# A change to a kernel

A Trainium2 kernel in Tile. Each change is traced through the code before it is run; then its result is given, and at the end why.

## The inputs

From the reference program:

~~~python
D_MODEL = 1024
BATCH = 1
SEQ = 2048
DEPTH = 1
CTX_LEN = 256
GRID_W = 64
N_HEADS = 8
HEAD_DIM = 64
D_ATT = N_HEADS * HEAD_DIM
WIN_ROWS_MAX = 8
WIN_COLS = 16
D_CONV = 512
CONV_WIDTH = 31
N_GROUPS = 4
EXPERTS_PER_GROUP = 8
N_EXPERTS = N_GROUPS * EXPERTS_PER_GROUP
TOP_K_IN_GROUP = 2
D_EXPERT = 512
MOE_BLOCK = 128
NORM_EPS = 1e-6
NEG_INF = -1e30
Q0 = 0
K0 = Q0 + D_ATT
V0 = K0 + D_ATT
GLU0 = V0 + D_ATT
GA0 = GLU0 + 2 * D_CONV
GB0 = GA0 + D_MODEL
D_IN = GB0 + D_MODEL
kernel_name = "hybrid_natten_conformer_hmoe_dit"
_drawn_inputs = setup_inputs
def setup_inputs(seed: int = 0) -> dict:
    key = jax.random.key(seed)
    ks = jax.random.split(key, 25)
    L, D = DEPTH, D_MODEL
    def nrm(k, shape, s):
        return jax.random.normal(k, shape, jnp.float32) * s
    return {
        "x": nrm(ks[0], (BATCH, SEQ, D), 1.0),
        "c": nrm(ks[1], (BATCH, D), 1.0),
        "ctx": nrm(ks[2], (BATCH, CTX_LEN, D), 1.0),
        "c_ctx": nrm(ks[3], (D,), 1.0),
        "w_mod": nrm(ks[4], (L, D, 6 * D), 0.5 * D ** -0.5),
        "b_mod": nrm(ks[5], (L, 6 * D), 0.01),
        "norm_mix": 1.0 + nrm(ks[6], (L, D), 0.02),
        "w_in": nrm(ks[7], (L, D, D_IN), D ** -0.5),
        "rpb": nrm(ks[8], (L, N_HEADS, 2 * WIN_ROWS_MAX - 1, 2 * WIN_COLS - 1), 0.1),
        "w_att_out": nrm(ks[9], (L, D_ATT, D), D_ATT ** -0.5),
        "conv_w": nrm(ks[10], (L, CONV_WIDTH, D_CONV), CONV_WIDTH ** -0.5),
        "conv_b": nrm(ks[11], (L, D_CONV), 0.01),
        "conv_ln_g": 1.0 + nrm(ks[12], (L, D_CONV), 0.02),
        "conv_ln_b": nrm(ks[13], (L, D_CONV), 0.01),
        "w_conv_out": nrm(ks[14], (L, D_CONV, D), D_CONV ** -0.5),
        "w_o": nrm(ks[15], (L, D, D), D ** -0.5),
        "norm_ffn": 1.0 + nrm(ks[16], (L, D), 0.02),
        "w_router_group": nrm(ks[17], (L, D, N_GROUPS), D ** -0.5),
        "b_router_group": nrm(ks[18], (L, N_GROUPS), 0.01),
        "w_router_expert": nrm(ks[19], (L, D, N_EXPERTS), D ** -0.5),
        "b_router_expert": nrm(ks[20], (L, N_EXPERTS), 0.01),
        "w_exp_gate": nrm(ks[21], (L, N_EXPERTS, D, D_EXPERT), D ** -0.5),
        "w_exp_up": nrm(ks[22], (L, N_EXPERTS, D, D_EXPERT), D ** -0.5),
        "w_exp_down": nrm(ks[23], (L, N_EXPERTS, D_EXPERT, D), D_EXPERT ** -0.5),
        "final_norm": 1.0 + nrm(ks[24], (D,), 0.02),
    }
def setup_inputs(seed=0):
    import zlib
    import numpy as np
    out = dict(_drawn_inputs(seed))
    spreads = {}
    factors = {'ctx': 3.399,
     'b_mod': 5.087,
     'norm_mix': 8.0,
     'rpb': 8.0,
     'conv_b': 8.0,
     'conv_ln_g': 8.0,
     'conv_ln_b': 8.0,
     'norm_ffn': 4.938,
     'b_router_group': 8.0,
     'b_router_expert': 8.0,
     'final_norm': 2.852}
    for name, (base, spread) in spreads.items():
        noise = np.random.default_rng([zlib.crc32(name.encode()), seed]).standard_normal(out[name].shape)
        drawn = base * np.exp(spread * noise) if base else spread * noise
        out[name] = __import__('jax').numpy.asarray(drawn.astype(out[name].dtype))
    for name, factor in factors.items():
        out[name] = (out[name] * factor).astype(out[name].dtype)
    return out
~~~

## The kernel

This version passes the check below. Parts that the changes do not touch are left out, as marked.

~~~python
from contextlib import ExitStack
import concourse.bass as bass
import concourse.tile as tile
from concourse import mybir
F32 = mybir.dt.float32
F32R = mybir.dt.float32r
BF16 = mybir.dt.bfloat16
I32 = mybir.dt.int32
AF = mybir.ActivationFunctionType
OP = mybir.AluOpType
AX = mybir.AxisListType
PSUM = bass.MemoryType.PSUM
DRAM = bass.MemoryType.DRAM
S, D, CTX = 2048, 1024, 256
H, HD = 8, 64
NE, DE = 32, 512
NCH, CW = 4, 512
CT, NT = 256, 2
# ... lines 19 to 25 stand in the diff
WR = (0, 4, 12, 20)
WC = (0, 8, 24, 32)
SKL = 23 * 64 + 8 * 64
TAPS = 31
PAD = 128
EPS = 1e-6
BIG = 1e30
def _f(ap):
    return ap.bitcast(F32)
class Net:
    def __init__(self, ctx, tc, I, out, scratch):
        self.ctx, self.tc, self.nc = ctx, tc, tc.nc
        self.I, self.out, self.scratch = I, out, scratch
        nc = tc.nc
        self.V, self.A, self.P, self.T, self.SY = nc.vector, nc.scalar, nc.gpsimd, nc.tensor, nc.sync
    def split(self, hi, lo, src):
        self.A.activation(out=hi, in_=src, func=AF.Copy)
        self.V.tensor_tensor(out=lo, in0=src, in1=_f(hi), op=OP.subtract)
    def rstd(self, pool, ss, n, scale, rows=128):
        V = self.V
        a = pool.tile([128, n], F32, name="rs_a")[:rows]
        V.tensor_scalar(out=a, in0=ss, scalar1=scale, scalar2=EPS, op0=OP.mult, op1=OP.add)
        r = pool.tile([128, n], F32, name="rs_r")[:rows]
        self.A.activation(out=r, in_=a, func=AF.Sqrt)
        y = pool.tile([128, n], F32, name="rs_y")[:rows]
        V.reciprocal(out=y, in_=r)
        V.tensor_tensor(out=r, in0=y, in1=y, op=OP.mult)
        V.tensor_tensor(out=r, in0=r, in1=a, op=OP.mult)
        V.tensor_scalar(out=r, in0=r, scalar1=-0.5, scalar2=1.5, op0=OP.mult, op1=OP.add)
        V.tensor_tensor(out=y, in0=y, in1=r, op=OP.mult)
        return y
    def rstd_v(self, tiles, ss, scale):
        V = self.V
        a, t, y = tiles
        V.tensor_scalar(out=a, in0=ss, scalar1=scale, scalar2=EPS, op0=OP.mult, op1=OP.add)
        V.tensor_scalar(out=t.bitcast(I32), in0=a.bitcast(I32), scalar1=1, scalar2=None, op0=OP.arith_shift_right)
        V.tensor_scalar(out=y.bitcast(I32), in0=t.bitcast(I32), scalar1=-1, scalar2=0x5F3759DF, op0=OP.mult, op1=OP.add)
        V.tensor_scalar(out=a, in0=a, scalar1=-0.5, scalar2=None, op0=OP.mult)
        for _ in range(3):
            V.tensor_tensor(out=t, in0=y, in1=y, op=OP.mult)
            V.tensor_tensor(out=t, in0=t, in1=a, op=OP.mult)
            V.scalar_tensor_tensor(out=y, in0=t, scalar=1.5, in1=y, op0=OP.add, op1=OP.mult)
        return y
    def constants(self):
        ctx, tc, V, P, SY, I = self.ctx, self.tc, self.V, self.P, self.SY, self.I
        cp = self.cp = ctx.enter_context(tc.tile_pool(name="const", bufs=1))
        diff = cp.tile([128, 128], F32, name="diff")
        P.iota(diff, pattern=[[1, 128]], base=0, channel_multiplier=-1, allow_small_or_imprecise_dtypes=True)
        self.ident = cp.tile([128, 128], F32, name="ident")
        V.tensor_scalar(out=self.ident, in0=diff, scalar1=0.0, scalar2=None, op0=OP.is_equal)
        self.tri = cp.tile([128, 128], BF16, name="tri")
        V.tensor_scalar(out=self.tri, in0=diff, scalar1=0.0, scalar2=None, op0=OP.is_gt)
        self.ones = cp.tile([128, 128], BF16, name="ones")
        V.memset(self.ones, 1.0)
        self.mod = cp.tile([128, 48], F32, name="mod")
        self.modc = cp.tile([128, 16], F32, name="modc")
        self.small = {}
        for n, w in (("norm_mix", 8), ("norm_ffn", 8), ("conv_b", 4), ("conv_ln_g", 4), ("conv_ln_b", 4),
                     ("b_mod", 48)):
            t = cp.tile([128, w], F32, name=n)
            self.nc.scalar.dma_start(out=t, in_=I[n])
            self.small[n] = t
        t = cp.tile([128, 4, TAPS], F32, name="conv_w")
        self.nc.scalar.dma_start(out=t, in_=I["conv_w"])
        self.small["conv_w"] = t
    def mod_first(self, pool, pp, tp, between):
        V, A, P, T, SY, I = self.V, self.A, self.P, self.T, self.SY, self.I
        sl = pool.tile([128, 8, 2], F32, name="sl")
        SY.dma_start(out=sl, in_=I["cc_t"])
        A.activation(out=sl, in_=sl, func=AF.Silu)
# ... lines 96 to 99 left out
        for half in range(2):
# ... lines 101 to 113 left out
            A.activation(out=m[:, 2 * half, :], in_=q[0], func=AF.Copy)
# ... lines 115 to 120 left out
    def stage_a(self, wcp):
        ctx, tc, nc = self.ctx, self.tc, self.nc
        V, A, P, T, SY, I = self.V, self.A, self.P, self.T, self.SY, self.I
        sc = self.scratch
        self.q_s = sc("q_s", [2, 4, 128, S], F32)
# ... lines 126 to 128 left out
        self.ga_s = sc("ga_s", [8, 128, S], F32)
        self.gb_s = sc("gb_s", [8, 128, S], F32)
        self.y_s = sc("y_s", [4, 128, S], F32)
# ... lines 132 to 138 left out
        xp = sx.enter_context(tc.tile_pool(name="x", bufs=2, side="right"))
# ... lines 140 to 143 left out
        def load_w(m, stage=None):
# ... lines 145 to 148 left out
            A.activation(out=h, in_=f, func=AF.Copy)
            P.tensor_tensor(out=l, in0=f, in1=_f(h), op=OP.subtract)
            return h, l
        def scale_chunk(xs):
            for t in range(0, len(xs), 2):
                ss = xp.tile([128, 2], F32, name="ss", bufs=4)
                for i in range(2):
                    j = jkp.tile([128, D], F32, name="junk")
                    A.activation(out=j, in_=xs[t + i], func=AF.Square, accum_out=ss[:, i:i + 1])
                r = self.rstd(xp, ss, 2, 1.0 / D)
                for i in range(2):
                    V.tensor_scalar(out=xs[t + i], in0=xs[t + i], scalar1=r[:, i:i + 1], scalar2=None, op0=OP.mult)
        wp = st.enter_context(tc.tile_pool(name="w", bufs=2))
        with tc.tile_pool(name="mod", bufs=1) as mp:
# ... lines 163 to 175 left out
        def ab(key, m):
            bm = small["b_mod"]
            a = self.cp.tile([128, 8], F32, name="a1" + key)
            b = self.cp.tile([128, 8], F32, name="b1" + key)
# ... lines 180 to 183 left out
        def load_chunk(c, q=P):
            src, nt = (I["x"], 4) if c < NCH else (I["ctx"], 2)
            base = c * 4 if c < NCH else 0
            xs = [xp.tile([128, D], F32, name="xt", bufs=XB) for _ in range(nt)]
            for t, x in enumerate(xs):
                q.dma_start(out=x, in_=src[(base + t) * 128:(base + t + 1) * 128, :])
            return xs
        def norm_chunk(c, loaded):
            xs, nt = loaded, len(loaded)
            a1, b1 = AB["x" if c < NCH else "c"]
            w = nt * 128
            def step(k):
                p = tpp.tile([128, CW], F32, name="tp")
                for t in range(nt):
                    T.transpose(p[:, t * 128:(t + 1) * 128], xs[t][:, k * 128:(k + 1) * 128], ident)
                f = xp.tile([128, CW], F32, name="hf")
                A.activation(out=f[:, :w], in_=p[:, :w], func=AF.Identity, scale=a1[:, k:k + 1], bias=b1[:, k:k + 1])
# ... lines 201 to 213 left out
        def do_qk(dst, i, w, c, scale, aside=()):
# ... lines 215 to 217 left out
            if scale == 1.0:
                self.split(h[:, :n], l[:, :n], p)
            else:
                A.activation(out=h[:, :n], in_=p, func=AF.Copy, scale=scale)
                V.scalar_tensor_tensor(out=l[:, :n], in0=p, scalar=scale, in1=_f(h[:, :n]), op0=OP.mult, op1=OP.subtract)
# ... lines 223 to 225 left out
                rows = lambda x: _f(x).rearrange("p (r j c) -> p r j c", r=8, j=4)
                A.activation(out=blocks(hb), in_=rows(h), func=AF.Copy)
                P.tensor_copy(out=blocks(lb), in_=rows(l))
                h, l = hb, lb
            f = (lambda t: t) if scale != 1.0 else _f
            SY.dma_start(out=dst[0, i, :, c * CW:c * CW + n], in_=f(h[:, :n]))
            SY.dma_start(out=dst[1, i, :, c * CW:c * CW + n], in_=f(l[:, :n]))
        def do_v(i, w, c):
            p, n = project(w, c)
            nt = n // 128
            f = xp.tile([128, CW], F32, name="hf")
            A.activation(out=f[:, :n], in_=p, func=AF.Copy)
            q = tpp.tile([128, CW], F32, name="tp")
            for t in range(nt):
                T.transpose(q[:, t * 128:(t + 1) * 128], f[:, t * 128:(t + 1) * 128], ident)
            o = xp.tile([128, 4, 2, 128], F32R, name="vs")
            q4 = q.rearrange("p (t h d) -> p t h d", t=4, h=2)[:, :nt]
            self.split(o[:, :nt, :, 0:64], o[:, :nt, :, 64:128], q4)
            for hh in range(2):
                SY.dma_start(out=self.v_s[2 * i + hh, c * CW:c * CW + n, :].rearrange("(t p) d -> p t d", p=128),
                             in_=_f(o[:, :nt, hh, :]))
# ... lines 247 to 251 left out
        def conv_block(i, u):
            acc = up.tile([128, S], F32, name="cacc")
            cw = small["conv_w"]
            def tap(t):
                if t == 0:
                    V.tensor_scalar(out=acc, in0=u[:, 0:S], scalar1=cw[:, i, 0:1], scalar2=small["conv_b"][:, i:i + 1],
                                    op0=OP.mult, op1=OP.add)
                else:
                    V.scalar_tensor_tensor(out=acc, in0=u[:, t:t + S], scalar=cw[:, i, t:t + 1], in1=acc,
# ... lines 261 to 297 left out
        xp = s3.enter_context(tc.tile_pool(name="v", bufs=2, side="right"))
# ... lines 299 to 310 left out
        for i in range(4):
            u = up.tile([128, S + 30], F32, name="u")
            V.memset(u[:, 0:15], 0.0)
            V.memset(u[:, S + 15:S + 30], 0.0)
# ... lines 315 to 323 left out
        def windows(h, j):
            t = self.v_s[h, 0:S].rearrange("(m r c) d -> r c m d", m=8, r=4, c=64)
# ... lines 326 to 353 left out
    def conv_norm(self, p, tp):
        V, A, T, SY = self.V, self.A, self.T, self.SY
        ident, small = self.ident, self.small
        z_s = self.z_s = self.scratch("z_s", [4, 128, S], F32)
        steps = []
        def chunk(c):
# ... lines 360 to 374 left out
            def norm():
                mv = X["mv"]
                r = self.rstd(p, mv[:, :, 1], 4, 1.0)
# ... lines 378 to 381 left out
            def swish(i):
# ... lines 383 to 386 left out
                A.activation(out=z, in_=q, func=AF.Silu, scale=small["conv_ln_g"][:, i:i + 1],
                             bias=small["conv_ln_b"][:, i:i + 1])
                SY.dma_start(out=z_s[i, :, cs], in_=z)
            steps.append(load)
            steps.extend([lambda t=t: stats(t) for t in range(4)])
            steps.append(norm)
            steps.extend([lambda i=i: swish(i) for i in range(4)])
        for c in range(NCH):
            chunk(c)
        return steps
    def conv_weights(self, p):
        A, P, SY, I = self.A, self.P, self.SY, self.I
        self.w_conv = []
        raw = self.conv_raw = lambda: p.tile([128, 4, CT], F32, name="raw", bufs=2)
        for k in range(4):
# ... lines 402 to 406 left out
            A.activation(out=h, in_=f, func=AF.Copy)
# ... lines 408 to 411 left out
    def conv_parts(self, p, f):
        zh = p.tile([128, 4, CT], F32R, name="zh")
        zl = p.tile([128, 4, CT], F32R, name="zl")
        self.A.activation(out=zh, in_=f, func=AF.Copy)
        self.P.tensor_tensor(out=zl, in0=f, in1=_f(zh), op=OP.subtract)
# ... lines 417 to 421 left out
    def stage_conv(self, between):
        tc = self.tc
        V, A, P, T, SY = self.V, self.A, self.P, self.T, self.SY
        self.ycg_s = self.scratch("ycg_s", [8, 128, S], F32)
        NC = S // CT
# ... lines 427 to 459 left out
    def bias_source(self, p):
        V, SY, I = self.V, self.SY, self.I
# ... lines 462 to 467 left out
        V.tensor_scalar(out=t[:, 16:47], in0=r, scalar1=-1.0, scalar2=None, op0=OP.mult)
# ... lines 469 to 481 left out
    def attention_start(self, hp, kp):
        V, P, SY = self.V, self.P, self.SY
        pi = kp.tile([128, 1], I32, name="pi")
        P.iota(pi, pattern=[[0, 1]], base=0, channel_multiplier=1)
        ri = kp.tile([128, 1], I32, name="ri")
        V.tensor_scalar(out=ri, in0=pi, scalar1=4, scalar2=None, op0=OP.arith_shift_right)
        rq = kp.tile([128, 1], F32, name="rq")
        V.tensor_copy(out=rq, in_=ri)
        cq = kp.tile([128, 1], F32, name="cq")
        V.tensor_copy(out=cq, in_=pi)
        V.scalar_tensor_tensor(out=cq, in0=rq, scalar=-16.0, in1=cq, op0=OP.mult, op1=OP.add)
        it = kp.tile([128, 32], F32, name="it")
        P.iota(it, pattern=[[1, 32]], base=0, channel_multiplier=0, allow_small_or_imprecise_dtypes=True)
# ... lines 495 to 519 left out
        rows = (12, 16, 12)
        tables = [[kp.tile([128, 8 + n, 32], F32, name=f"W{x}{k}") for k, n in enumerate(rows)] for x in range(2)]
# ... lines 522 to 530 left out
        def bias(h, c):
# ... lines 532 to 534 left out
            for k, r0 in enumerate((4, 0, 0)):
                n = rows[k]
                P.tensor_tensor(out=t[k][:, 8:8 + n, :], in0=w[:, r0:r0 + n, :],
                                in1=rm[k][:, :, None].to_broadcast([128, n, 32]), op=OP.add)
            HS[h, "W", c] = t
        def queries(h):
            b, r = h // 2, (h % 2) * 64
            q = HS[h, "q"] = hp.tile([128, S], F32R, name="q")
            for a in range(2):
                P.dma_start(out=q[a * 64:(a + 1) * 64], in_=self.q_s[0, b, r:r + 64, :])
        def queries_low(h):
            b, r = h // 2, (h % 2) * 64
            q = QL[h] = hp.tile([128, S], F32R, name="ql")
# ... lines 548 to 557 left out
        def values_ctx(h):
            v = HS[h, "vc"] = hp.tile([128, 2, 128], F32R, name="vc")
            P.dma_start(out=v, in_=self.v_s[h, S:SK, :].rearrange("(t p) d -> p t d", p=128))
        self.at = HS, QL, Ps, PTs, (load_bias, bias, queries, queries_low, keys, values, values_ctx), it
# ... lines 562 to 568 left out
    def stage_attention(self, ap):
        tc = self.tc
        V, A, P, T, SY, I = self.V, self.A, self.P, self.T, self.SY, self.I
        ident = self.ident
        HS, QL, Ps, PTs, (load_bias, bias, queries, queries_low, keys, values, values_ctx), it = self.at
        att = self.att = ap.tile([128, 4, S], F32, name="att")
        grid = lambda t: t.rearrange("p (r c) -> p r c", c=64)
        with ExitStack() as st:
            wp = st.enter_context(tc.tile_pool(name="aw", bufs=2))
            sp = st.enter_context(tc.tile_pool(name="as", bufs=2, space=PSUM))
            tp = st.enter_context(tc.tile_pool(name="at", bufs=3, space=PSUM))
            both = st.enter_context(tc.tile_pool(name="ao", bufs=1, space=PSUM)).tile([128, 2, 256], F32, name="o")
# ... lines 581 to 584 left out
            def qk(n):
# ... lines 586 to 593 left out
                win = lambda t: grid(t[:, 0:S])[:, WR[i]:WR[i] + nr, WC[j]:WC[j] + 32]
                for o, kk in ((s[:, 0, 256:512], k[:, S:SK]), (s[:, 1, 0:nr * 32], win(k))):
                    T.matmul(o, at(q), kk, start=True, stop=False)
                    T.matmul(o, at(ql), kk, start=False, stop=True)
                mc = wp.tile([128, 1], F32, name="mc", bufs=4)
                sb = wp.tile([128, 768], F32, name="sb", bufs=2)
                t = HS[h, "W", kind[j]][kind[i]]
                V.tensor_tensor_reduce(out=sb[:, 0:w], in0=s.rearrange("p a b -> p (a b)")[:, 256:256 + w],
                                       in1=t.rearrange("p a b -> p (a b)"), scale=1.0, scalar=BIG, op0=OP.add, op1=OP.min,
                                       accum_out=mc)
                return w, sb, mc
            def probs(n, x):
                w, sb, mc = x
                p = Ps[n % 3].rearrange("p a b -> p (a b)")
                A.activation(out=p[:, 0:w], in_=sb[:, 0:w], func=AF.Exp, scale=-1.0, bias=mc,
# ... lines 609 to 611 left out
            def trans(n):
# ... lines 613 to 616 left out
                for blocks, x0 in GROUPS[i]:
                    m = len(blocks)
                    t = tp.tile([128, 4, 128], F32, name="t")
                    for x, b in enumerate(blocks):
                        T.transpose(t[:, x, :], p[:, b, :], ident)
                    self.split(th[:, x0:x0 + m, cols], tl[:, x0:x0 + m, cols], t[:, :m, :])
            def pv(g):
# ... lines 624 to 626 left out
                tiles = [vc[:, 0], vc[:, 1]] + [v[:, 3 * y + m] for m in range(5)]
                o = both[:, y]
                def part(a, b):
                    for x in range(a, b):
                        last = x == 6
                        if not last:
                            T.matmul(o, tiles[x], th[:, x, :], start=(x == 0), stop=False)
                        T.matmul(o[0:64], tiles[x][:, 0:64], tl[:, x, :], start=False, stop=False)
                        if last:
                            T.matmul(o, tiles[x], th[:, x, :], start=False, stop=True)
                def out():
                    r = (h % 2) * 64
                    w = wp.tile([64, 2, 256], F32, name="ot")
                    for x in range(2):
                        A.activation(out=w[:, x], in_=o[64 * x:64 * x + 64], func=AF.Copy)
# ... lines 642 to 644 left out
                return [lambda: part(0, 3), lambda: part(3, 7), out]
            def normalise(b, j):
                rd = wp.tile([128, 4, 2], F32, name="rd")
                rx = wp.tile([128, 4, 2, 64], F32, name="rx")
                def spread():
                    for x in range(2):
                        V.reciprocal(out=rd[:, :, x], in_=den[2 * b + x][:, 4 * j:4 * j + 4])
                    A.activation(out=rx, in_=rd[:, :, :, None].to_broadcast([128, 4, 2, 64]), func=AF.Copy)
                def scale():
                    t = tp.tile([128, 4, 128], F32, name="t")
                    for x in range(4):
                        T.transpose(t[:, x, :], rx[:, x].rearrange("p a b -> p (a b)"), ident)
                    z = grid(att[:, b, :])[:, :, 16 * j:16 * j + 16]
                    V.tensor_tensor(out=z, in0=z, in1=t.rearrange("p a (r c) -> p (a r) c", c=16), op=OP.mult)
                return [spread, lambda: None, lambda: None, scale]
# ... lines 660 to 689 left out
            steps = []
# ... lines 691 to 693 left out
            for n in range(-2, N + 2):
# ... lines 695 to 704 left out
                elif n >= 3:
# ... lines 706 to 709 left out
                    if g % 2:
                        if h % 2:
                            steps += normalise(h // 2, j)
                        if g // 2 + 2 < 4 * H:
                            values((g // 2 + 2) // 4, (g // 2 + 2) % 4)
                if steps:
                    steps.pop(0)()
                if n in (26, 56, 86, 116):
                    load_out(len(self.w_att))
            for f in steps:
                f()
    def mod_rest(self, p, jkp):
        V, A, SY, I = self.V, self.A, self.SY, self.I
        mod, small = self.mod, self.small
        self.rows = self.scratch("rows", [4, D], F32)
        scb = p.tile([128, D], F32, name="scb2", bufs=1)
        SY.dma_start(out=scb, in_=I["cc"][0:1, :].to_broadcast([128, D]))
        A.activation(out=scb, in_=scb, func=AF.Silu)
# ... lines 728 to 733 left out
        def finish():
            V.tensor_tensor(out=mod[:, 16:48], in0=mod[:, 16:48], in1=small["b_mod"][:, 16:48], op=OP.add)
            v4 = p.tile([128, 4, 8], F32, name="v4", bufs=1)
            V.tensor_copy(out=v4[:, 0], in_=mod[:, 16:24])
            V.scalar_tensor_tensor(out=v4[:, 1], in0=mod[:, 32:40], scalar=1.0, in1=small["norm_ffn"], op0=OP.add,
                                   op1=OP.mult)
            V.tensor_copy(out=v4[:, 2], in_=mod[:, 24:32])
            V.tensor_copy(out=v4[:, 3], in_=mod[:, 40:48])
            SY.dma_start(out=self.rows.rearrange("r (k p) -> p r k", p=128), in_=v4)
        return [lambda j=j: dot(j) for j in range(16, 48)] + [finish]
    def stage_out(self, merging):
        ctx, tc, nc = self.ctx, self.tc, self.nc
        V, A, P, T, SY, I = self.V, self.A, self.P, self.T, self.SY, self.I
        sc, ident, att = self.scratch, self.ident, self.att
        self.acc_s = sc("acc_s", [S + 128, D], F32)
        self.h2_s = sc("h2_s", [S + 128, D], F32)
        self.tab_s = sc("tab_s", [S * NE, 2], F32)
        cp = self.cp
        base = self.base = cp.tile([128, NE], F32, name="base")
        V.memset(base, 0.0)
        with ExitStack() as st:
            wp = st.enter_context(tc.tile_pool(name="ow", bufs=1))
            p = st.enter_context(tc.tile_pool(name="ot", bufs=2))
            rp = st.enter_context(tc.tile_pool(name="rt", bufs=2))
# ... lines 758 to 762 left out
            def load_o(k):
                h = wp.tile([128, D], F32R, name=f"woh{k}")
                l = wp.tile([128, D], F32R, name=f"wol{k}")
                f = rows[k // 2] if k in (1, 3) else p.tile([128, D], F32, name="xo", bufs=2)
                SY.dma_start(out=f, in_=I["w_o"][:, k, :])
                (V if k in G1_V else P).tensor_tensor(out=f, in0=f, in1=g1r, op=OP.mult)
                A.activation(out=h, in_=f, func=AF.Copy)
# ... lines 770 to 784 left out
            def tables():
                it = wp.tile([128, NE, 2], F32, name="it")
                V.memset(it, 0.0)
                P.iota(it[:, :, 0], pattern=[[0, NE]], base=S, channel_multiplier=1, allow_small_or_imprecise_dtypes=True)
                SY.dma_start(out=self.tab_s.rearrange("(b p e) c -> p b (e c)", p=128, e=NE),
                             in_=it.rearrange("p e c -> p (e c)")[:, None, :].to_broadcast([128, S // 128, 2 * NE]))
                z = p.tile([128, D], F32, name="xn", bufs=2)
                V.memset(z, 0.0)
                SY.dma_start(out=self.acc_s[S:, :], in_=z)
                SY.dma_start(out=self.h2_s[S:, :], in_=z)
# ... lines 795 to 811 left out
            def products(m, ahl, ks, q=None):
                ah, al = ahl
                if q is None:
# ... lines 815 to 830 left out
            def out_half(t, half, mhl, x):
                mh, ml = mhl
                ts, hs = slice(t * 128, (t + 1) * 128), slice(half * CW, (half + 1) * CW)
                q = pp.tile([128, CW], F32, name="pp")
                for k in range(8):
                    T.matmul(q, mh[:, k, ts], wo[k][0][:, hs], start=(k == 0), stop=False)
                    T.matmul(q, mh[:, k, ts], wo[k][1][:, hs], start=False, stop=False)
                    T.matmul(q, ml[:, k, ts], wo[k][0][:, hs], start=False, stop=(k == 7))
                V.tensor_tensor(out=x[:, hs], in0=q, in1=x[:, hs], op=OP.add)
            def tokens_out(c, t, x):
                r0 = (c * NT + t) * 128
                SY.dma_start(out=self.acc_s[r0:r0 + 128, :], in_=x)
                ss = rp.tile([128, 1], F32, name="ss")
                h = p.tile([128, D], F32, name="xn", bufs=2)
                A.activation(out=h, in_=x, func=AF.Square, accum_out=ss)
                r = self.rstd(rp, ss, 1, 1.0 / D)
# ... lines 847 to 851 left out
                SY.dma_start(out=self.h2_s[r0:r0 + 128, :], in_=h)
# ... lines 853 to 903 left out
            def gate(c, gl, gm, v1, v2):
# ... lines 905 to 918 left out
                src = self.cp.tile([128, NT, 2, 2], F32, name="src", bufs=4)
# ... lines 920 to 923 left out
            def assign(c, m, a1, a2, parts):
# ... lines 925 to 938 left out
                for k, (o, i) in enumerate((a1, a2)):
# ... lines 940 to 944 left out
                ix = self.cp.tile([128, NT, 2], I32, name="ix", bufs=4)
# ... lines 946 to 955 left out
            def first_rows(m, pb):
                at = rp.tile([128, NT], F32, name="at")
                V.scalar_tensor_tensor(out=at, in0=pb[:, :, 0], scalar=1.0, in1=m[:, :, 0], op0=OP.add, op1=OP.mult)
                t1 = rp.tile([128, NT], F32, name="t1")
                V.tensor_scalar(out=t1, in0=tok[:, S // 128 - NT:], scalar1=1.0, scalar2=None, op0=OP.add)
# ... lines 961 to 974 left out
            NC = S // CT
# ... lines 976 to 979 left out
            a2r, b2r = rows = [wp.tile([128, D], F32, name=f"row{r}") for r in range(2)]
            row = lambda r, t: SY.dma_start(out=t, in_=self.rows[r:r + 1, :].to_broadcast([128, D]))
# ... lines 982 to 986 left out
            for c in range(NC + 1):
                prev, now = c > 0, c < NC
                lg = lp.tile([128, CT], F32, name="lg") if prev else None
                if now:
# ... lines 991 to 1004 left out
                    xs = [tokens_in(c, t) for t in range(NT)]
# ... lines 1006 to 1027 left out
                if now:
                    out_half(0, 0, mhl, xs[0])
                    if todo:
                        assign(*todo.pop(0))
                if prev:
                    logit(3, lg, HL.pop(3))
                    f = p.tile([72, CT], F32, name="lgf", bufs=1)
                    A.activation(out=f, in_=lg[:72], func=AF.Copy)
                if now:
                    out_half(0, 1, mhl, xs[0])
                    hn.append(tokens_out(c, 0, xs[0]))
                if prev:
                    todo.append((c - 1, *choose(logits(f))))
                if now:
                    out_half(1, 0, mhl, xs[1])
                    out_half(1, 1, mhl, xs[1])
                    hn.append(tokens_out(c, 1, xs[1]))
# ... lines 1045 to 1048 left out
    def fetch(self, d, e, n):
        f = self.wr_pool.tile([128, D], F32, name="ws", bufs=WS)
        self.SY.dma_start(out=f, in_=self.I["w_gu" if d is self.WG else "w_d"][e, n])
        self.raw[d is self.WG, e, n] = f
    def load(self, d, e, n):
        A, V, P = self.A, self.V, self.P
        gu = d is self.WG
# ... lines 1056 to 1058 left out
        pool, tag, bufs = (self.wr_pool, "a", GB) if gu and n < 3 else (self.wl_pool, "b", GB) if gu else (self.wl_pool, "d", DB)
        h = pool.tile([128, D], F32R, name="wh" + tag, bufs=bufs)
        l = pool.tile([128, D], F32R, name="wl" + tag, bufs=bufs)
        A.activation(out=h, in_=f, func=AF.Copy)
# ... lines 1063 to 1074 left out
    def stage_moe(self):
        ctx, tc, nc = self.ctx, self.tc, self.nc
        V, A, P, T, SY, I = self.V, self.A, self.P, self.T, self.SY, self.I
        ident = self.ident
        IO = bass.IndirectOffsetOnAxis
        with ExitStack() as st:
            cp = st.enter_context(tc.tile_pool(name="mc", bufs=1))
# ... lines 1082 to 1087 left out
            cnt = cp.tile([1, NE], I32, name="cnt")
            V.tensor_copy(out=cnt, in_=self.base[0:1, :])
            V.tensor_scalar(out=cnt, in0=cnt, scalar1=63, scalar2=None, op0=OP.add)
            V.tensor_scalar(out=cnt, in0=cnt, scalar1=6, scalar2=None, op0=OP.arith_shift_right)
            g2r = cp.tile([128, D], F32, name="g2r")
            SY.dma_start(out=g2r, in_=self.rows[3:4, :].to_broadcast([128, D]))
            slot = cp.tile([128, NE, 2], F32, name="slot")
            SY.dma_start(out=slot, in_=self.tab_s[0:128 * NE, :].rearrange("(p e) c -> p e c", p=128))
            slo = cp.tile([128, NE, 2], F32, name="slo")
            SY.dma_start(out=slo, in_=self.tab_s[128 * NE:256 * NE, :].rearrange("(p e) c -> p e c", p=128))
            ids = cp.tile([128, NE], I32, name="ids")
            V.tensor_copy(out=ids, in_=slot[:, :, 0])
            ido = cp.tile([128, NE], I32, name="ido")
            V.tensor_copy(out=ido, in_=slo[:, :, 0])
            _, nblk = nc.values_load_multi_w_load_instructions(
                cnt, min_val=0, max_val=S // 64,
                skip_runtime_bounds_check_because="an expert has at most one slot per token")
            pah = cp.tile([128, 4, 128], F32R, name="pah")
            pal = cp.tile([128, 4, 128], F32R, name="pal")
            ps = cp.tile([128, DE], F32, name="ps")
            xo = cp.tile([128, 8, 128], F32R, name="xo")
            xol = cp.tile([128, 8, 128], F32R, name="xol")
            yo = cp.tile([128, D], F32, name="yo")
            P.memset(yo, 0.0)
            yt = cp.tile([128, D], F32, name="yt")
            yq = [yp.tile([128, CW], F32, name=f"y{half}") for half in range(2)]
            yw = cp.tile([64, D], F32, name="yw")
            WG, WD, load = self.WG, self.WD, self.load
            def gather(x, idx, src=self.h2_s):
                P.indirect_dma_start(out=x, out_offset=None, in_=src[:, :], in_offset=IO(ap=idx, axis=0))
                return x
            def rows_t(x, to=None):
                xh, xl = to or [p.tile([128, 8, 128], F32R, name=n, bufs=1) for n in ("xh", "xl")]
                def step(b):
                    t = tp.tile([128, 4, 128], F32, name="t")
                    for k in range(4):
                        T.transpose(t[:, k, :], x[:, (b * 4 + k) * 128:(b * 4 + k + 1) * 128], ident)
                    self.split(xh[:, b * 4:b * 4 + 4, :], xl[:, b * 4:b * 4 + 4, :], t)
                return (xh, xl), [lambda: step(0), lambda: step(1)]
            def add_rows(y, n, idx):
                P.indirect_dma_start(out=self.acc_s[:, :], out_offset=IO(ap=idx, axis=0), in_=y[:n], in_offset=None,
# ... lines 1129 to 1140 stand in the diff
                xh, xl = x
                at = lambda n: [f() for f in mid.get(n, ())]
                def turn(half):
                    t = tp.tile([128, 4, 128], F32, name="t")
                    for k in range(2):
                        T.transpose(t[:, k, :], ps[:, half * 256 + k * 128:half * 256 + (k + 1) * 128], ident)
                    ks = slice(2 * half, 2 * half + 2)
                    self.split(pah[:, ks, :], pal[:, ks, :], t[:, 0:2, :])
                for half in range(2):
                    q = gp.tile([128, 2, 256], F32, name="g")
                    for n in range(4):
                        h, l = WG[e][4 * half + n]
                        for j in range(2):
                            k, c = 2 * n + j, slice(j * CW, (j + 1) * CW)
                            T.matmul(q, xh[:, k, :], h[:, c], start=(k == 0), stop=False)
                            T.matmul(q, xh[:, k, :], l[:, c], start=False, stop=False)
                            T.matmul(q, xl[:, k, :], h[:, c], start=False, stop=(k == 7))
                        at(4 * half + n)
                        if half and n == 2:
                            turn(0)
                    a = ps[:, half * 256:half * 256 + 256]
                    A.activation(out=a, in_=q[:, 0, :], func=AF.Silu)
                    V.scalar_tensor_tensor(out=a, in0=a, scalar=w, in1=q[:, 1, :], op0=OP.mult, op1=OP.mult)
                for f in between:
                    f()
                y, qs = yt, yq
                for k in range(4):
                    h, l = WD[e][k]
                    for half, q in enumerate(qs):
                        c = slice(half * CW, (half + 1) * CW)
                        T.matmul(q, pah[:, k, :], h[:, c], start=(k == 0), stop=False)
                        T.matmul(q, pah[:, k, :], l[:, c], start=False, stop=False)
                        T.matmul(q, pal[:, k, :], h[:, c], start=False, stop=(k == 3))
                    if k == 0:
                        turn(1)
                    at(8 + k)
                def results():
                    V.tensor_tensor(out=y[:, 0:CW], in0=qs[0], in1=g2r[:, 0:CW], op=OP.mult)
                    A.activation(out=y[:, CW:D], in_=qs[1], func=AF.Copy)
                    P.tensor_tensor(out=y[:, CW:D], in0=y[:, CW:D], in1=g2r[:, CW:D], op=OP.mult)
                    if z is None:
# ... lines 1182 to 1192 left out
            def block64(e, idx, w, z=None, y=None, aside=()):
# ... lines 1194 to 1200 left out
                def turn(ks):
                    t = tp.tile([128, 4, 128], F32, name="t")
                    for i, k in enumerate(ks):
# ... lines 1204 to 1206 left out
                for half, a, b in ((0, 0, 256), (1, 0, 128), (1, 128, 256)):
                    w2 = b - a
                    q = gp.tile([128, 2, 256], F32, name="g")[:, :, 0:w2]
                    for n in range(4):
                        h, l = WG[e][4 * half + n]
                        for j in range(2):
                            k = 2 * n + j
                            hw, lw = (z.rearrange("p (j x c) -> p j x c", j=2, x=2)[:, j, :, a:b] for z in (h, l))
                            pair(q, xo[:, k, :], hw, lw, k == 0, k == 7)
                        if a and n == 1:
                            turn((0, 1))
                        if aside and (w2 == 256 or n % 2):
                            aside.pop(0)()
                    s = p.tile([64, 2, 256], F32, name="s", bufs=2)[:, :, 0:w2]
                    A.activation(out=s, in_=q[64:128], func=AF.Copy)
                    V.tensor_tensor(out=s, in0=q[0:64], in1=s, op=OP.add)
                    A.activation(out=s[:, 0, :], in_=s[:, 0, :], func=AF.Silu)
                    V.scalar_tensor_tensor(out=ps[0:64, half * 256 + a:half * 256 + b], in0=s[:, 0, :], scalar=w,
                                           in1=s[:, 1, :], op0=OP.mult, op1=OP.mult)
                if z is None:
                    y = yt
                qs = yq
                def down(k, halves=(0, 1)):
                    h, l = WD[e][k]
                    for half in halves:
                        c = slice(half * CW, (half + 1) * CW)
                        pair(qs[half], pah[:, k, :], h[:, c], l[:, c], k == 0, k == 3)
                free = lambda: aside and aside.pop(0)()
                down(0)
                turn((2,))
                free()
                down(1)
                free()
                down(2, (0,))
                turn((3,))
                free()
                down(2, (1,))
                down(3)
                for half, q in enumerate(qs):
# ... lines 1246 to 1256 stand in the diff
                        cnt[0:1, e:e + 8], engines=(mybir.EngineType.Pool,), min_val=0, max_val=S // 64,
                        skip_runtime_bounds_check_because="an expert has at most one slot per token")[1]
                with tc.If(self.beyond[e % 8] > 2):
                    with tc.If(self.beyond[e % 8] <= 3) as few:
                        gather(yo[0:64], ido[0:64, e:e + 1])
                    with few.Else():
                        gather(yo, ido[:, e:e + 1])
            def second(e):
                x, steps = rows_t(yo, (xo, xol))
                for f in steps:
                    f()
                block(e, x, ido[:, e:e + 1], slo[:, e, 1:2])()
            st.enter_context(tc.manual_schedule())
            order = [(WG, n) for n in range(8)] + [(WD, n) for n in range(4)]
            ahead = [(WG, 0), (WG, 1)]
            ld = lambda e, d, n: (lambda: load(d, e, n))
            new = lambda e: gather(p.tile([128, D], F32, name="xg", bufs=2), ids[:, e:e + 1])
            xg = {0: self.x0, 1: new(1)}
            x, steps = rows_t(xg.pop(0))
            steps[0]()
            steps[1]()
            for e in range(NE):
                more = e + 1 < NE
                rest(e)
                if e + 2 < NE:
                    xg[e + 2] = new(e + 2)
                late = [ld(e, d, n) for d, n in order if n not in d.get(e, ())]
                mid = {n: [] for n in range(12)}
                late[0]()
                late[1]()
                for n, f in zip((0, 1, 2, 3, 4, 5, 6, 8), late[2:]):
                    mid[n].append(f)
                if more:
                    for n, (d, m) in enumerate(ahead):
                        mid[8].append(ld(e + 1, d, m))
                mid[10].append(lambda: rows_t64(yo))
                nx, steps = rows_t(xg.pop(e + 1)) if more else (None, ())
                if not more:
                    break
                tc.mark_branch_hint_location(f"more{e}", hint=nblk[e] > 2, engines=[mybir.EngineType.PE])
                results = block(e, x, ids[:, e:e + 1], slot[:, e, 1:2], mid, steps)
                x = nx
                with tc.If(nblk[e] > 2, label=f"more{e}", preferred_fallthrough_block=True) as more_rows:
                    results()
                    with tc.If(nblk[e] <= 3) as few:
                        block64(e, ido[0:64, e:e + 1], slo[0:64, e, 1:2])
                    with few.Else():
                        with tc.If(nblk[e] <= 4) as few:
                            second(e)
                        with few.Else():
                            second(e)
                            with tc.For_i(4, nblk[e], 1) as b:
                                sl = p.tile([64, 2], F32, name="sl", bufs=1)
                                SY.dma_start(out=sl, in_=self.tab_s.rearrange("(p e) c -> p e c", e=NE)[bass.ds(b * 64, 64), e, :])
                                si = p.tile([64, 1], I32, name="si", bufs=1)
                                V.tensor_copy(out=si, in_=sl[:, 0:1])
                                gather(yo[0:64], si[:, 0:1])
                                rows_t64(yo)
                                block64(e, si[:, 0:1], sl[:, 1:2])
                with more_rows.Else():
                    results()
            e = NE - 1
            fn = p.tile([128, D], F32, name="xg", bufs=2)
            SY.dma_start(out=fn, in_=I["final_norm"].to_broadcast([128, D]))
            z = gather(p.tile([128, D], F32, name="xg", bufs=2), ids[:, e:e + 1], self.acc_s)
            nt = S // 128
            xs, rows = [], lambda t: slice(t * 128, (t + 1) * 128)
            def read(x):
                SY.dma_start(out=x, in_=self.acc_s[rows(len(xs)), :])
                xs.append(x)
            def reads():
                for _ in range(9):
                    read(sp.tile([128, D], F32, name="ws", bufs=WS))
                for t in ("wha", "wla") * 2:
                    read(_f(sp.tile([128, D], F32R, name=t, bufs=GB)))
                for t in ("xh", "xl"):
                    read(_f(p.tile([128, 8, 128], F32R, name=t, bufs=1)).rearrange("p k c -> p (k c)"))
            mid[8].append(reads)
            mid[10].append(lambda: gather(yo[0:64], ido[0:64, e:e + 1], self.acc_s))
            block(e, x, ids[:, e:e + 1], slot[:, e, 1:2], mid, z=z)()
# ... lines 1337 to 1364 stand in the diff
                for f in aside:
                    f()
# ... lines 1367 to 1385 stand in the diff
                scale(z, self.rstd(p, s1, 1, 1.0 / D, 64), 64)
            put = put_rows(y, 128, ids[:, e:e + 1])
            with tc.If(nblk[e] > 2):
                put64 = put_rows(yo[0:64], 64, ido[0:64, e:e + 1])
                tc.declare_no_dep(put64.ins, put.ins, reason="an expert's slots hold different rows")
                with tc.If(nblk[e] > 3):
                    with tc.For_i(3, nblk[e], 1) as b:
                        sl = p.tile([64, 2], F32, name="sl", bufs=1)
                        SY.dma_start(out=sl, in_=self.tab_s.rearrange("(p e) c -> p e c", e=NE)[bass.ds(b * 64, 64), e, :])
                        si = p.tile([64, 1], I32, name="si", bufs=1)
                        V.tensor_copy(out=si, in_=sl[:, 0:1])
                        gather(yo[0:64], si[:, 0:1])
                        rows_t64(yo)
                        gather(yo[0:64], si[:, 0:1], self.acc_s)
                        block64(e, si[:, 0:1], sl[:, 1:2], yo[0:64], y)
                        finish64(yo[0:64])
                        put_rows(yo[0:64], 64, si[:, 0:1])
_INS = ["x", "ctx", "cc", "cc_t", "w_mod_n", "w_mod_t", "b_mod", "norm_mix", "w_in", "rpb", "w_att", "conv_w", "conv_b", "conv_ln_g",
        "conv_ln_b", "w_conv", "w_o", "norm_ffn", "w_r", "b_r", "w_gu", "w_d", "final_norm"]
def _layout(np, i):
    a = {k: np.asarray(v) for k, v in i.items()}
    o = {}
    col = lambda v, n: np.ascontiguousarray(v.reshape(n, 128).T)
    o["x"] = a["x"].reshape(S, D)
    o["ctx"] = a["ctx"].reshape(CTX, D)
    o["cc"] = np.stack([a["c"].reshape(D), a["c_ctx"].reshape(D)])
    o["cc_t"] = np.ascontiguousarray(o["cc"].reshape(2, 8, 128).transpose(2, 1, 0))
    o["w_mod_n"] = np.ascontiguousarray(a["w_mod"][0][:, :2 * D]).reshape(8, 128, 2 * D)
    o["w_mod_t"] = np.ascontiguousarray(a["w_mod"][0].T).reshape(48, 128, D)
    o["b_mod"] = col(a["b_mod"][0], 48)
    o["norm_mix"] = col(a["norm_mix"][0], 8)
    o["norm_ffn"] = col(a["norm_ffn"][0], 8)
    o["w_in"] = np.ascontiguousarray(a["w_in"][0].reshape(8, 128, 36, 128).transpose(2, 1, 0, 3))
    o["rpb"] = a["rpb"][0].reshape(120, 31)
    kp = lambda w, k: np.ascontiguousarray(w.reshape(k, 128, -1).transpose(1, 0, 2))
    o["w_att"] = kp(a["w_att_out"][0], 4)
    o["w_conv"] = kp(a["w_conv_out"][0], 4)
    o["w_o"] = kp(a["w_o"][0], 8)
    o["conv_w"] = np.ascontiguousarray(a["conv_w"][0].reshape(TAPS, 4, 128).transpose(2, 1, 0))
    for n in ("conv_b", "conv_ln_g", "conv_ln_b"):
# ... lines 1426 to 1433 left out
def build(tc, I, out, scratch=None, stop=None):
    with ExitStack() as ctx:
        if scratch is None:
# ... lines 1437 to 1453 left out
        if stop == "att":
            d = scratch("att_s", [128, 4, S], F32)
# ... lines 1456 to 1463 left out
def kernel(**inputs):
# ... lines 1465 to 1469 left out
    arrays, I = {}, {}
    for n in _INS:
        v = np.ascontiguousarray(laid[n])
        arrays[f"in_{n}_dram"] = v
        I[n] = nc.dram_tensor(f"in_{n}_dram", v.shape, mybir.dt.from_np(v.dtype), kind="ExternalInput").ap()
    out = nc.dram_tensor("out_0_dram", (S + PAD, D), F32, kind="ExternalOutput").ap()
# ... lines 1476 to 1478 left out
    return r.results[0]["out_0_dram"][:S].reshape(1, S, D)
~~~

## The check

Each version is built for the chip and then run in the instruction-level simulator with its race detector on. The run must end, and the outputs must be finite and agree with the reference within bounds. A version can fail by a data race, a semaphore race, a deadlock, NaN or inf, wrong values, a read of memory that it has not written, or a refusal by the build. The simulator fills memory that was never written with NaN and refuses most reads of bytes that still belong to an earlier tile. Tile gives a tile its slot at its first write; tiles of one tag take their slots in the order in which the code first writes them, while other ready work may be reordered; a deadlock over slots is found when the kernel is built.

## Change 1, to the kernel above

~~~diff
--- before.py
+++ after.py
@@ -19,7 +19,6 @@
 GB, DB, WS = 5, 4, 9
 XB = 8
 G1_V = (1, 3, 5, 7)
-OTHER = (2, 5, 12)
 FIRST_X = (6, 8, 10, 12)
 POOL_LO = (("g", 1), ("d", 2))
 SK = S + CTX
@@ -1129,12 +1128,8 @@
                                      compute_op=OP.add)
             def square(ss, i, y, n=128):
                 A.activation(out=junk[:n], in_=y, func=AF.Square, accum_out=ss[:n, i:i + 1])
-            def scale(y, r, n=128, other=False):
-                if other:
-                    A.activation(out=y, in_=y, func=AF.Copy, scale=r)
-                    P.tensor_tensor(out=y, in0=y, in1=fn[:n], op=OP.mult)
-                else:
-                    V.scalar_tensor_tensor(out=y, in0=y, scalar=r, in1=fn[:n], op0=OP.mult, op1=OP.mult)
+            def scale(y, r, n=128):
+                V.scalar_tensor_tensor(out=y, in0=y, scalar=r, in1=fn[:n], op0=OP.mult, op1=OP.mult)
             def put_rows(y, n, idx):
                 return P.indirect_dma_start(out=self.out[:, :], out_offset=IO(ap=idx, axis=0), in_=y, in_offset=None)
             def block(e, x, idx, w, mid={}, between=(), z=None):
@@ -1246,11 +1241,11 @@
                     c = slice(half * CW, (half + 1) * CW)
                     A.activation(out=y[0:64, c], in_=q[64:128], func=AF.Copy)
                     V.tensor_tensor(out=y[0:64, c], in0=q[0:64], in1=y[0:64, c], op=OP.add)
-                P.tensor_tensor(out=y[0:64], in0=y[0:64], in1=g2r[0:64], op=OP.mult)
+                (P if z is None else V).tensor_tensor(out=y[0:64], in0=y[0:64], in1=g2r[0:64], op=OP.mult)
                 if z is None:
                     add_rows(y, 64, idx)
                 else:
-                    P.tensor_tensor(out=z, in0=y[0:64], in1=z, op=OP.add)
+                    V.tensor_tensor(out=z, in0=y[0:64], in1=z, op=OP.add)
             def rest(e):
                 if e % 8 == 0:
                     self.beyond = nc.values_load_multi_w_load_instructions(
@@ -1337,28 +1332,31 @@
             y = yt
             read(p.tile([128, D], F32, name="xg", bufs=2))
             junk = cp.tile([128, D], BF16, name="junk")
-            tiles = ([*range(4), nt], [*range(4, 10)], [*range(10, 13)], [*range(13, nt), nt + 1])
+            tiles = ([*range(4)], [*range(4, 9)], [*range(9, 14)], [14, 15, nt, nt + 1])
             xs += [y, yo[0:64]]
             ss = [cp.tile([128, len(ts)], F32, name=f"fs{i}") for i, ts in enumerate(tiles)]
             V.memset(ss[3], 1.0)
             part = lambda t: [t in ts for ts in tiles].index(True)
-            rs = [[cp.tile([128, len(ts)], F32, name=f"r{n}{i}") for n in "ary"] for i, ts in enumerate(tiles)]
+            r0 = [cp.tile([128, len(tiles[0])], F32, name=f"r{n}") for n in "ary"]
             r = {}
-            def sums(i, t):
+            def sums(t):
+                i = part(t)
                 square(ss[i], tiles[i].index(t), xs[t], 64 if t > nt else 128)
-            def finish(i, t):
-                n = 64 if t > nt else 128
-                scale(xs[t], r[i][:n, tiles[i].index(t):tiles[i].index(t) + 1], n, other=t in OTHER)
+            def finish(t):
+                n, i = 64 if t > nt else 128, part(t)
+                scale(xs[t], r[i][:n, tiles[i].index(t):tiles[i].index(t) + 1], n)
                 if t < nt:
                     SY.dma_start(out=self.out[rows(t), :], in_=xs[t])
-            root = lambda i: r.update({i: self.rstd_v(rs[i], ss[i], 1.0 / D)})
+            def root(i):
+                if i == 0:
+                    r[i] = self.rstd_v(r0, ss[i], 1.0 / D)
+                else:
+                    r[i] = self.rstd(cp, ss[i], len(tiles[i]), 1.0 / D)
             def finishing():
-                S = lambda *ts: [lambda t=t: sums(part(t), t) for t in ts]
-                F = lambda *ts: [lambda t=t: finish(part(t), t) for t in ts]
-                R = lambda i: [lambda: root(i)]
-                steps = [S(0), S(1), S(2), S(3, nt) + R(0), S(4) + F(0), S(5) + F(1), S(6) + F(2), S(7, 8) + F(3),
-                         S(9) + R(1), S(10) + F(4, 5), S(11) + F(6, 7)]
-                return [lambda fs=fs: [f() for f in fs] for fs in steps]
+                S, F = (lambda t: lambda: sums(t)), (lambda t: lambda: finish(t))
+                both = lambda f, g: lambda: (f(), g())
+                return [S(0), S(1), S(2), lambda: None, S(3), lambda: root(0), F(0), S(4), both(S(5), F(1)),
+                        both(S(6), F(2)), both(S(7), F(3))]
             with tc.If(nblk[e] > 2) as more_rows:
                 aside = finishing()
                 block64(e, ido[0:64, e:e + 1], slo[0:64, e, 1:2], yo[0:64], yw, aside)
@@ -1367,19 +1365,18 @@
             with more_rows.Else():
                 for f in finishing():
                     f()
-            end = lambda t: finish(part(t), t)
-            sums(2, 12)
-            end(8)
-            end(9)
+            sums(8)
+            root(1)
+            for t in range(9, 14):
+                sums(t)
+                finish(t - 5)
             root(2)
-            for t in (13, 14, 15, nt + 1):
-                sums(3, t)
-            end(10)
-            end(11)
-            end(12)
+            for t, f in zip((nt + 1, nt, 14, 15), range(9, 13)):
+                sums(t)
+                finish(f)
             root(3)
-            for t in (13, 14, 15, nt, nt + 1):
-                end(t)
+            for t in (nt + 1, nt, 13, 14, 15):
+                finish(t)
             s1 = cp.tile([64, 1], F32, name="fs1")
             def finish64(z):
                 square(s1, 0, z, 64)
~~~

### Trace

**1. Hunks in order.**
- `OTHER` is deleted.
- `scale` loses `other`; every row tile now takes one DVE `scalar_tensor_tensor` on `y`, `r` and `fn`.
- `block64`: the multiply by `g2r` and the add into `z` move from Pool to DVE when `z` is given.
- `tiles` is regrouped. The twelve `rs` tiles (`r{n}{i}`) become three `r0` tiles. `sums` and `finish` find their group through `part`.
- `root(i)` calls `rstd_v` on `r0` for i = 0, and `self.rstd(cp, ...)` otherwise. The latter writes tiles named `rs_a`, `rs_r`, `rs_y` in pool `mc`.
- `finishing()` returns a new list.
- The tail after the If/Else is reordered.

**2. Is `OTHER` or `other=` still used?** The printed lines used the name only in the old `finish`, which is replaced. `scale(z, self.rstd(p, s1, 1, 1.0 / D, 64), 64)` passes three positional arguments, which fit the new signature. No dangling name is printed.

**3. Are the operands moved to DVE legal?** `y[0:64]` is `yw` or `yt`, `g2r[0:64]` is SBUF, and `z` is `yo[0:64]`. All start at partition 0, so the two SBUF inputs share a quadrant and the Trainium skill's DVE hang clause, which needs inputs starting in different quadrants, does not apply. No PSUM operand is in either instruction. In the For_i call `y` is `yt`; Tile orders its write against the earlier `put_rows(y, ...)`. In `scale`, the inputs `y` and `fn[:n]` also start at 0, and `r[...]` is a `[n,1]` F32 column. Legal.

**4. Groups and columns.** `nt = 16`. `reads` gives 9 + 4 + 2 = 15 tiles and the later `xg` read makes 16. Then `xs += [y, yo[0:64]]` gives indices 16 and 17. The groups are [0..3], [4..8], [9..13], [14,15,16,17], with widths 4, 5, 5, 4. Every t from 0 to 17 is in exactly one group. Index 17 is 64 rows high, in column 3 of `ss[3]`; rows 64 to 127 come from `V.memset(ss[3], 1.0)`. No unwritten byte is read by `rstd` over 128 rows.

**5. Are all sums made before their root?** `finishing()` order: S0, S1, S2, nothing, S3, root(0), F0, S4, S5+F1, S6+F2, S7+F3. Group 0 is complete before root(0). In the tail, `sums(8)` completes 4..8 before `root(1)`. The loop t = 9..13 does sums 9..13 and finishes 4..8; `root(2)` follows. The zip does sums 17, 16, 14, 15 with finishes 9, 10, 11, 12; `root(3)` follows. The last loop finishes 17, 16, 13, 14, 15. Each index is finished once, and each sum precedes its own in-place finish.

**6. Does `block64` consume the list safely?** `free = lambda: aside and aside.pop(0)()` and the inner pops are guarded by `aside`. Width 256: four pops. Each of the two 128-wide passes pops at n = 1 and 3: four more. Three `free()` calls: eleven in all, equal to the list length. Any remainder would be run by `for f in aside: f()`. The placeholder lambda issues nothing.

**7. Do the branches agree on `r[0]`?** Both If and Else call `root(0)` while tracing, and `rstd_v` returns `y` from the same `r0` list. The tail never reads `r[0]`, since finishes 0..3 are inside both branches. This closes on `end`-free tail indices 4..17.

**8. Slots of the new tiles.** `cp = st.enter_context(tc.tile_pool(name="mc", bufs=1))`. In `rstd`: `y = pool.tile([128, n], F32, name="rs_y")[:rows]`, with no `bufs` argument. Tiles of one name share the pool's slots, so `rs_a`, `rs_r` and `rs_y` have one slot each. `rstd` is called on `cp` three times. Can each call get its slot?

- root(1): `V.reciprocal(out=y, in_=r)` is the first write of the first `rs_y`. Readers: finish(4)..finish(8).
- root(2): its first write of `rs_y` needs the first tile released. The last reader is finish(8), in the loop's last trip (t = 13), before `root(2)`. It proceeds.
- root(3): its first write needs the second tile released. Readers of the second are finish(9), (10), (11), (12) in the zip, and finish(13), because `part(13)` is 2. The call is in `for t in (nt + 1, nt, 13, 14, 15): finish(t)`, after `root(3)`.

So the DVE reciprocal of root(3) waits for release of r[2]. That release depends on the DVE `scalar_tensor_tensor` of finish(13), which stands behind it on the same engine. `rs_a` and `rs_r` have no reader outside their own call, so only `rs_y` is affected.

**9. Can finish(13) be moved ahead?** Its inputs are `xs[13]`, `r[2]` and `fn`, none made by root(3). A free scheduler could place it first. But the stage runs under `st.enter_context(tc.manual_schedule())`, entered before this code and still open. Its definition is not printed; the name says that written order is kept. The printed code fits this: for each next expert, `rows_t` takes the single `xh` slot (bufs=1) through `between`, after the last gate matmul has read the old one. In written order root(3) comes first, then finish(17) and finish(16), which need root(3)'s result, then finish(13). DVE would stop at the reciprocal, and the release it needs would never come.

**10. Would it instead be a stale read?** Tile's release of a tile depends on all its accessors, so the slot is not handed over while finish(13) is outstanding. The outcome is a wait, not overwritten bytes or wrong scales. The deleted version had separate names `r{n}{i}`, so no such sharing existed there.

**11. Remaining places.** Space: nine or so tiles of 20 bytes or less disappear and a few appear, so growth is negligible. `fn` and `z` in `xg` (bufs=2) are unchanged: the last `xg` read can take z's slot after `block(...)()` has read it. The `Sqrt` activation on ScalarE costs a table switch, not correctness.

**12. Weighing.** The single-slot `rs_y` cycle between root(3) and finish(13) is the only fault found, and under written order it is met when the kernel is built. The remaining doubt is whether the manual schedule might let finish(13) slip ahead, in which case the version would pass. The forecast is a slot deadlock.

Verdict before the run: it deadlocks (chance of passing: 10 in 100).

### Result

The version deadlocked.

~~~text
DeadlockException: Deadlock detected!
Tile rs_y_37433 (needed by I-37434, InstReciprocal from kernel.py::50) is waiting for a slot of tag 'rs_y' (without tag= or offset=, a tile's tag is its name) of pool 'mc' (bufs=1); all of that tag's slots are held by rs_y_37411.
If the tiles on a line above must be live at the same time, raise bufs= for their tag or give some of them another tag.
  line 1473, in kernel: with tile.TileContext(nc) as tc:
~~~

## Trying a fix

Step 8 found this fault: `rs_y_37433`, needed by the `InstReciprocal` of `root(3)`, waits for the one slot of tag `rs_y` in pool `mc`, held by `rs_y_37411`, the tile of `root(2)`. A repair must put `finish(13)` before `root(3)`; that needs no second slot.

~~~diff
--- before.py
+++ after.py
@@ -1375,6 +1375,7 @@
                 sums(t)
                 finish(f)
+            finish(13)
             root(3)
-            for t in (nt + 1, nt, 13, 14, 15):
+            for t in (nt + 1, nt, 14, 15):
                 finish(t)
             s1 = cp.tile([64, 1], F32, name="fs1")
~~~

Every reader of the second `rs_y` now precedes the third one's first write, as `finish(8)` already precedes `root(2)`. `sums(13)` and `root(2)` still come before `finish(13)`, and indices 4 to 17 are each finished once. No tile or byte is added. The remaining risk is a second fault that the build's stop has hidden, such as one in a left-out line or in the DVE forms of `block64`; none is visible in the printed code. Chance of passing: 88 in 100.

The patched version passed the check.

The run confirms that the shared slot was the only fault the check met; the patched version was not run on a chip. The patch cures the fault for the check. It gives up issuing `root(3)` ahead of `finish(13)`. "A repair must put `finish(13)` before `root(3)`" is too strong: a separate name or a second slot for the later result would also end the wait.

## Why change 1 failed

A tile that a helper allocates under a fixed name, with no `bufs` argument, in a pool with `bufs=1` can be written again only after the last reader of the earlier one. The message states the basis: a tile's tag is its name. Before the change, `rstd` had the same lines, but each group root used `rstd_v` with its own tiles `rs[i]`, so no group's result waited for another's slot.

On a chip. The build stops while the instructions are being ordered, so no program exists and nothing reaches a chip.

The trace in hindsight. The forecast was right. Step 8 decided it, and its list of readers holds.

One false figure: step 11 says "nine or so tiles of 20 bytes or less disappear". The old group `[*range(4, 10)]` has six columns, so its three tiles take 24 bytes per partition each. The space finding stands.

Step 9 rested on a guess: the definition of `manual_schedule` is not printed, and written order was inferred from its name and from `rows_t`. The result settles that doubt for this case, since the scheduler did not move `finish(13)` ahead. The patched version also passes with the groups of step 4 and the DVE operands of step 3 unchanged, and with the order of step 5 changed only in the place of `finish(13)`. No second fault was named, and none showed.

To carry over. When a change replaces per-group result tiles by a helper that allocates under a fixed name in a pool with `bufs=1`, list for each call the last reader of its result. Under a manual schedule, check that this reader is written before the next call's first write of that name. With n slots for the name, check instead that no more than n - 1 earlier results still have a reader to come at that first write.
